# A change to a kernel

A Trainium2 kernel in Tile for eight cores. Each change is traced through the code before it is run; then its result is given, and at the end why.

## The inputs

From the reference program:

~~~python
D_MODEL = 1024
BATCH = 1
SEQ = 512
DEPTH = 1
D_MIX = D_MODEL
D_RNN = D_MIX // 2
RNN_BLOCKS = 8
RNN_BW = D_RNN // RNN_BLOCKS
CONV_W = 4
RG_C = 8.0
D_ATT = D_MIX - D_RNN
HEAD_DIM = 64
N_HEADS = D_ATT // HEAD_DIM
Q_BLOCK = 128
D_FF = 2816
N_IN = 2 * D_RNN + 3 * D_ATT
EPS = 1e-6
kernel_name = "hybrid_rglru_stickbreaking_macaron"
_drawn_inputs = setup_float32
def setup_float32(seed: int = 0) -> dict:
    key = jax.random.key(0)
    ks = jax.random.split(key, 24)
    f32 = jnp.float32
    def nrm(k, shape, scale):
        return jax.random.normal(k, shape, f32) * scale
    def gain(k, n):
        return 1.0 + 0.02 * jax.random.normal(k, (DEPTH, n), f32)
    a_base = jax.random.uniform(ks[13], (DEPTH, D_RNN), f32, 0.9, 0.999)
    s = a_base ** (1.0 / RG_C)
    rg_lambda = jnp.log(s) - jnp.log1p(-s)
    return {
        "x": nrm(ks[0], (BATCH, SEQ, D_MODEL), 1.0),
        "ffn1_norm": gain(ks[1], D_MODEL),
        "ffn1_w_gate": nrm(ks[2], (DEPTH, D_MODEL, D_FF), D_MODEL ** -0.5),
        "ffn1_w_up": nrm(ks[3], (DEPTH, D_MODEL, D_FF), D_MODEL ** -0.5),
        "ffn1_w_down": nrm(ks[4], (DEPTH, D_FF, D_MODEL), D_FF ** -0.5),
        "mix_norm": gain(ks[5], D_MODEL),
        "w_in": nrm(ks[6], (DEPTH, D_MODEL, N_IN), D_MODEL ** -0.5),
        "conv_w": nrm(ks[7], (DEPTH, CONV_W, D_RNN), CONV_W ** -0.5),
        "conv_b": nrm(ks[8], (DEPTH, D_RNN), 0.01),
        "rg_w_a": nrm(ks[9], (DEPTH, RNN_BLOCKS, RNN_BW, RNN_BW), RNN_BW ** -0.5),
        "rg_b_a": nrm(ks[10], (DEPTH, D_RNN), 0.01),
        "rg_w_x": nrm(ks[11], (DEPTH, RNN_BLOCKS, RNN_BW, RNN_BW), RNN_BW ** -0.5),
        "rg_b_x": nrm(ks[12], (DEPTH, D_RNN), 0.01),
        "rg_lambda": rg_lambda,
        "q_norm": gain(ks[14], HEAD_DIM),
        "k_norm": gain(ks[15], HEAD_DIM),
        "rnn_out_norm": gain(ks[16], D_RNN),
        "attn_out_norm": gain(ks[17], D_ATT),
        "w_out": nrm(ks[18], (DEPTH, D_MIX, D_MODEL), D_MIX ** -0.5),
        "ffn2_norm": gain(ks[19], D_MODEL),
        "ffn2_w_gate": nrm(ks[20], (DEPTH, D_MODEL, D_FF), D_MODEL ** -0.5),
        "ffn2_w_up": nrm(ks[21], (DEPTH, D_MODEL, D_FF), D_MODEL ** -0.5),
        "ffn2_w_down": nrm(ks[22], (DEPTH, D_FF, D_MODEL), D_FF ** -0.5),
    }
def setup_float32(seed=0):
    import zlib
    import numpy as np
    out = dict(_drawn_inputs(seed))
    spreads = {}
    factors = {'ffn1_norm': 5.355,
     'mix_norm': 2.892,
     'rg_b_a': 64.0,
     'rg_b_x': 64.0,
     'q_norm': 8.0,
     'k_norm': 8.0,
     'rnn_out_norm': 133.124,
     'attn_out_norm': 137.052,
     'ffn2_norm': 30.559,
     'conv_b': 6.765}
    for name, (base, spread) in spreads.items():
        noise = np.random.default_rng([zlib.crc32(name.encode()), seed]).standard_normal(out[name].shape)
        drawn = base * np.exp(spread * noise) if base else spread * noise
        out[name] = __import__('jax').numpy.asarray(drawn.astype(out[name].dtype))
    for name, factor in factors.items():
        out[name] = (out[name] * factor).astype(out[name].dtype)
    return out
def setup_inputs():
    return {k: jnp.asarray(v).astype(jnp.bfloat16) for k, v in setup_float32(0).items()}
~~~

## The kernel

This version passes the check below.

~~~python
import concourse.bass as bass
import concourse.tile as tile
from concourse import mybir
AF = mybir.ActivationFunctionType
ALU = mybir.AluOpType
BF = mybir.dt.bfloat16
F32 = mybir.dt.float32
HF = mybir.dt.float16
I32 = mybir.dt.int32
G8 = [list(range(8))]
EPS = 1e-6
NEG = -1e30
FCH = ((0, 128), (128, 128), (256, 96))
def input_shard_spec():
    s = ("core_a", "core_b", "hbm")
    col = (None, None, s)
    return {
        "ffn1_w_gate": col,
        "ffn1_w_up": col,
        "ffn1_w_down": (None, s, None),
        "ffn2_w_gate": col,
        "ffn2_w_up": col,
        "ffn2_w_down": (None, s, None),
        "conv_w": col,
        "conv_b": (None, s),
        "rg_w_a": (None, s, None, None),
        "rg_b_a": (None, s),
        "rg_w_x": (None, s, None, None),
        "rg_b_x": (None, s),
        "rg_lambda": (None, s),
    }
def kernel(tc, ins, outs):
    nc = tc.nc
    pid = nc.partition_id()
    out = outs[0][0]
    x = ins["x"][0]
    with tc.sbuf_pool(name="sb", bufs=1) as sb, tc.sbuf_pool(name="wk", bufs=2) as wk, tc.psum_pool(
        name="ps", bufs=8
    ) as pp:
        def S(shape, dt, name, tag=None):
            return sb.tile(shape, dt, name=name, tag=tag or name)
        def W(shape, dt, name, bufs=None):
            return wk.tile(shape, dt, name=name, bufs=bufs) if bufs else wk.tile(shape, dt, name=name)
        def PS(shape, dt=F32):
            return pp.tile(shape, dt, name="ps", tag="ps")
        xt = [S([128, 1024], BF, f"xt{t}") for t in range(4)]
        for t in range(2):
            nc.sync.dma_start(out=xt[t][:], in_=x[128 * t : 128 * t + 128, :])
        vec = S([41, 128], BF, "vec")
        nc.vector.memset(vec[:], 0.0)
        dq = nc.scalar
        dq.dma_start(out=vec[0:8, :], in_=ins["ffn1_norm"].rearrange("o (c p) -> (o c) p", p=128))
        dq.dma_start(out=vec[8:16, :], in_=ins["mix_norm"].rearrange("o (c p) -> (o c) p", p=128))
        dq.dma_start(out=vec[16:24, :], in_=ins["ffn2_norm"].rearrange("o (c p) -> (o c) p", p=128))
        dq.dma_start(out=vec[24:32, 0:64], in_=ins["rnn_out_norm"].rearrange("o (c p) -> (o c) p", p=64))
        dq.dma_start(out=vec[24:32, 64:128], in_=ins["attn_out_norm"].rearrange("o (c p) -> (o c) p", p=64))
        dq.dma_start(out=vec[32:33, 0:64], in_=ins["q_norm"][:, :])
        dq.dma_start(out=vec[32:33, 64:128], in_=ins["k_norm"][:, :])
        dq.dma_start(out=vec[33:37, 0:64], in_=ins["conv_w"][0])
        dq.dma_start(out=vec[37:38, 0:64], in_=ins["conv_b"][:, :])
        dq.dma_start(out=vec[38:39, 0:64], in_=ins["rg_b_a"][:, :])
        dq.dma_start(out=vec[39:40, 0:64], in_=ins["rg_b_x"][:, :])
        dq.dma_start(out=vec[40:41, 0:64], in_=ins["rg_lambda"][:, :])
        def load_ffn(pref):
            wg = S([128, 3, 8, 128], BF, pref + "g")
            wu = S([128, 3, 8, 128], BF, pref + "u")
            wd = S([128, 3, 1024], BF, pref + "d")
            return wg, wu, wd
        def dma_gu(pref, wg, wu, f):
            f0, fn = FCH[f]
            vg = ins[pref + "_w_gate"][0].rearrange("(c p) f -> p c f", p=128)
            vu = ins[pref + "_w_up"][0].rearrange("(c p) f -> p c f", p=128)
            nc.sync.dma_start(out=wg[:, f, :, 0:fn], in_=vg[:, :, f0 : f0 + fn])
            nc.sync.dma_start(out=wu[:, f, :, 0:fn], in_=vu[:, :, f0 : f0 + fn])
        def dma_d(pref, wd):
            v = ins[pref + "_w_down"][0]
            nc.sync.dma_start(out=wd[:, 0:2, :], in_=v[0:256, :].rearrange("(c p) d -> p c d", p=128))
            nc.sync.dma_start(out=wd[0:96, 2, :], in_=v[256:352, :])
        w1 = load_ffn("f1")
        w2 = load_ffn("f2")
        for f in range(3):
            dma_gu("ffn1", w1[0], w1[1], f)
        for t in range(2, 4):
            nc.sync.dma_start(out=xt[t][:], in_=x[128 * t : 128 * t + 128, :])
        dma_d("ffn1", w1[2])
        xo = S([64, 1024], BF, "xo")
        xh = x.rearrange("(h r s) d -> h r s d", h=2, r=8)
        for h in range(2):
            nc.sync.dma_start(
                out=xo[32 * h : 32 * h + 32, :],
                in_=xh[h, bass.ds(pid, 1), :, :].rearrange("o s d -> (o s) d"),
            )
        wi = S([128, 8, 5, 64], BF, "wi")
        w5 = ins["w_in"][0].rearrange("(c p) (g n) -> p c g n", p=128, g=5)
        for g in range(5):
            nc.sync.dma_start(out=wi[:, :, g, :], in_=w5[:, :, g, bass.ds(pid * 64, 64)])
        wax = S([64, 2, 64], BF, "wax")
        nc.sync.dma_start(out=wax[:, 0, :], in_=ins["rg_w_a"][0, 0])
        nc.sync.dma_start(out=wax[:, 1, :], in_=ins["rg_w_x"][0, 0])
        wo = S([128, 8, 1024], BF, "wo")
        nc.sync.dma_start(out=wo[0:64, :, :], in_=ins["w_out"][0, 0:512, :].rearrange("(c p) d -> p c d", p=64))
        nc.sync.dma_start(out=wo[64:128, :, :], in_=ins["w_out"][0, 512:1024, :].rearrange("(c p) d -> p c d", p=64))
        for f in range(3):
            dma_gu("ffn2", w2[0], w2[1], f)
        dma_d("ffn2", w2[2])
        gp = nc.gpsimd
        ident = S([128, 128], BF, "ident")
        identh = S([128, 128], HF, "identh")
        negm = S([128, 128], BF, "negm")
        bones512 = S([128, 2], BF, "bones512")
        ind64 = S([128, 2], BF, "ind64")
        onec = S([128, 1], BF, "onec")
        mhalf = S([128, 4], F32, "mhalf")
        ones32 = S([32, 128], F32, "ones32")
        zer = S([128, 512], F32, "zer")
        gp.memset(ident[:], 0.0)
        gp.affine_select(
            out=ident[:], in_=ident[:], compare_op=ALU.not_equal, fill=1.0, base=0, pattern=[[-1, 128]], channel_multiplier=1
        )
        gp.tensor_copy(identh[:], ident[:])
        gp.memset(mhalf[:], -0.5)
        gp.memset(negm[:], 0.0)
        gp.affine_select(
            out=negm[:], in_=negm[:], compare_op=ALU.is_gt, fill=NEG, base=0, pattern=[[-1, 128]], channel_multiplier=1
        )
        for t_, v_ in ((bones512, 1.0 / 512), (ind64, 1.0 / 64)):
            gp.memset(t_[:], 0.0)
            gp.memset(t_[0:64, 0:1], v_)
            gp.memset(t_[64:128, 1:2], v_)
        gp.memset(onec[:], 1.0 / 1024)
        gp.memset(ones32[:], 1.0)
        gp.memset(zer[:], 0.0)
        vps = PS([128, 48], BF)
        nc.tensor.transpose(vps[:, 0:41], vec[:], ident[0:41, 0:41])
        vc = S([128, 41], F32, "vc")
        nc.vector.tensor_copy(vc[:], vps[:, 0:41])
        gq = S([64, 1], F32, "gq")
        nc.vector.tensor_scalar(gq[:], vc[0:64, 32:33], 0.0625, None, ALU.mult)
        hb = S([64, 2], F32, "hb")
        nc.vector.tensor_scalar(hb[:], vc[0:64, 38:40], 0.5, None, ALU.mult)
        spl = S([64, 1], F32, "spl")
        nc.scalar.activation(out=spl[:], in_=vc[0:64, 40:41], func=AF.Softplus, scale=-1.0)
        c4 = S([64, 1], F32, "c4")
        nc.vector.tensor_scalar(c4[:], spl[:], 4.0, None, ALU.mult)
        nc4 = S([64, 1], F32, "nc4")
        nc.vector.tensor_scalar(nc4[:], spl[:], -4.0, None, ALU.mult)
        dg = S([64, 4, 64], BF, "dg")
        for t in range(4):
            gp.tensor_scalar(dg[:, t, :], ident[0:64, 0:64], vc[0:64, 33 + t : 34 + t], None, ALU.mult)
        def ffn_gu(w, rhs, hT, hsc):
            wg, wu, _ = w
            for f, (f0, fn) in enumerate(FCH):
                g = PS([128, 256])
                u = PS([128, 256])
                for c in range(8):
                    nc.tensor.matmul(g[0:fn, :], lhsT=wg[:, f, c, 0:fn], rhs=rhs(c), start=(c == 0), stop=(c == 7))
                for c in range(8):
                    nc.tensor.matmul(u[0:fn, :], lhsT=wu[:, f, c, 0:fn], rhs=rhs(c), start=(c == 0), stop=(c == 7))
                th = W([128, 256], F32, "th")
                nc.scalar.activation(out=th[0:fn, :], in_=g[0:fn, :], func=AF.Tanh, scale=0.5)
                sg = W([128, 256], F32, "sg")
                nc.vector.scalar_tensor_tensor(
                    out=sg[0:fn, :], in0=th[0:fn, :], scalar=1.0, in1=g[0:fn, :], op0=ALU.add, op1=ALU.mult
                )
                nc.vector.scalar_tensor_tensor(
                    out=hT[0:fn, f, :], in0=sg[0:fn, :], scalar=hsc, in1=u[0:fn, :], op0=ALU.mult, op1=ALU.mult
                )
        def ffn_down_rs(w, hT, tag, dt):
            wd = w[2]
            recs = []
            for pc in range(2):
                snd = S([128, 8, 4, 32], dt, f"snd{tag}{pc}", f"snd{tag[1:]}{pc}")
                rec = S([128, 8, 4, 32], dt, f"rec{tag}{pc}")
                for cp in range(2):
                    d = PS([128, 2, 256])
                    for ci in range(2):
                        c = pc * 4 + cp * 2 + ci
                        for f, (f0, fn) in enumerate(FCH):
                            nc.tensor.matmul(
                                d[:, ci, :],
                                lhsT=wd[0:fn, f, 128 * c : 128 * c + 128],
                                rhs=hT[0:fn, f, :],
                                start=(f == 0),
                                stop=(f == 2),
                            )
                    o_ = snd[:, :, cp * 2 : cp * 2 + 2, :].rearrange("p r c s -> p c r s")
                    i_ = d[:].rearrange("p c (r s) -> p c r s", r=8)
                    if cp == 0:
                        nc.vector.tensor_copy(o_, i_)
                    else:
                        nc.scalar.copy(o_, i_)
                with tc.collective(replica_groups=G8, shared_outs=[rec[:]], sems=1) as cc:
                    (rv,) = cc.sems
                    inc = cc.remote_dma_broadcast_einops(
                        rec[:].rearrange("p r c s -> p r (c s)"),
                        snd[:].rearrange("p r c s -> p r (c s)"),
                        remote_sem=rv,
                        rearrange="R P S F -> S P R F",
                    )
                    cc.wait_inc(rv, inc, acquire=[rec[:]])
                recs.append(rec)
            acc = PS([128, 8, 32])
            for pc in range(2):
                for r in range(8):
                    nc.tensor.matmul(
                        acc[:, 4 * pc : 4 * pc + 4, :], lhsT=ident[:], rhs=recs[pc][:, r, :, :], start=(r == 0), stop=(r == 7)
                    )
            return acc
        def norm_ag(xr_, gcol, tag):
            sq = W([128, 8, 32], BF, "sq")
            nc.vector.tensor_tensor(out=sq[:], in0=xr_[:], in1=xr_[:], op=ALU.mult)
            xg = W([128, 8, 32], F32, "xg")
            gp.tensor_tensor(
                out=xg[:], in0=xr_[:], in1=vc[:, gcol : gcol + 8].unsqueeze(2).to_broadcast([128, 8, 32]), op=ALU.mult
            )
            ss = PS([32, 1])
            for c in range(8):
                nc.tensor.matmul(ss[:], lhsT=sq[:, c, :], rhs=onec[:], start=(c == 0), stop=(c == 7))
            e = W([32, 1], F32, "e32")
            nc.vector.tensor_scalar(e[:], ss[:], EPS, None, ALU.add)
            r1 = W([32, 1], F32, "r32")
            gp.tensor_tensor(out=r1[:], in0=e[:], in1=mhalf[0:32, 0:1], op=ALU.pow)
            dr = W([32, 32], F32, "dr32")
            nc.vector.tensor_scalar(dr[:], ident[0:32, 0:32], r1[:], None, ALU.mult)
            r = PS([128, 32])
            nc.tensor.matmul(r[:], lhsT=ones32[:], rhs=dr[:], start=True, stop=True)
            xn = S([128, 8, 32], HF, f"xn{tag}")
            nc.vector.tensor_tensor(out=xn[:], in0=xg[:], in1=r[:].unsqueeze(1).to_broadcast([128, 8, 32]), op=ALU.mult)
            xa = S([128, 8, 8, 32], HF, f"xa{tag}")
            gather(xa[:].rearrange("p r c s -> p r (c s)"), xn[:].rearrange("p c s -> p (c s)"), xa[:])
            return xa
        def gather(o_, i_, whole):
            with tc.collective(replica_groups=G8, shared_outs=[whole], sems=1) as cc:
                (rv,) = cc.sems
                inc = cc.remote_dma_broadcast_einops(o_, i_, remote_sem=rv, repeat="R P F -> S P R F")
                cc.wait_inc(rv, inc, acquire=[whole])
        xT = [S([128, 8, 256], HF, f"xT{h}") for h in range(2)]
        junk = S([128, 1024], BF, "junk")
        ssx = S([128, 4], F32, "ssx")
        def prep_x(h):
            for t in (2 * h, 2 * h + 1):
                nc.scalar.activation(out=junk[:], in_=xt[t][:], func=AF.Square, accum_out=ssx[:, t : t + 1])
                rr = W([128, 1], F32, "rr")
                rq = W([128, 1], F32, "rq")
                nc.vector.tensor_scalar(rq[:], ssx[:, t : t + 1], 1.0 / 1024, EPS, ALU.mult, ALU.add)
                gp.tensor_tensor(out=rr[:], in0=rq[:], in1=mhalf[:, 0:1], op=ALU.pow)
                xs = W([128, 1024], HF, "xs")
                nc.vector.tensor_scalar(xs[:], xt[t][:], rr[:], None, ALU.mult)
                for cq in range(2):
                    tp = PS([128, 4, 128], HF)
                    for ci in range(4):
                        c = cq * 4 + ci
                        nc.tensor.transpose(tp[:, ci, :], xs[:, 128 * c : 128 * c + 128], identh[:])
                    for ci in range(4):
                        c = cq * 4 + ci
                        dst = xT[h][:, c, (t % 2) * 128 : (t % 2) * 128 + 128]
                        if ci % 2 == 0:
                            nc.vector.tensor_scalar(dst, tp[:, ci, :], vc[:, c : c + 1], None, ALU.mult)
                        else:
                            nc.scalar.activation(out=dst, in_=tp[:, ci, :], func=AF.Copy, scale=vc[:, c : c + 1])
        x1 = [S([128, 8, 32], F32, f"x1{h}") for h in range(2)]
        x2 = [S([128, 8, 32], F32, f"x2{h}") for h in range(2)]
        xoT = S([128, 8, 64], BF, "xoT")
        hT1 = [S([128, 3, 256], HF, f"hT1{h}") for h in range(2)]
        hT2 = [S([128, 3, 256], BF, f"hT2{h}") for h in range(2)]
        xbuf = S([64, 515], HF, "xbuf")
        nc.vector.memset(xbuf[:, 0:3], 0.0)
        kT = S([64, 512], HF, "kT")
        qT = S([64, 512], HF, "qT")
        vS = S([128, 4, 64], HF, "vS")
        Sx = [S([128, 513], F32, f"Sx{t}") for t in range(2)]
        gp.memset(Sx[1][:, 512:513], 1.0)
        hst = S([64, 512], F32, "hst")
        ysnd = [S([128, 8, 32], BF, f"ysnd{h}") for h in range(2)]
        yrec = [S([128, 8, 32], BF, f"yrec{h}") for h in range(2)]
        def mixer(h, xa):
            s0 = 256 * h
            pq = PS([128, 256])
            px = PS([128, 256])
            for c in range(8):
                nc.tensor.matmul(pq[:], lhsT=wi[:, c, 2:4, :], rhs=xa[:, :, c, :], start=(c == 0), stop=(c == 7))
            for c in range(8):
                nc.tensor.matmul(px[:], lhsT=wi[:, c, 0:2, :], rhs=xa[:, :, c, :], start=(c == 0), stop=(c == 7))
            pv = PS([64, 256])
            for c in range(8):
                nc.tensor.matmul(pv[:], lhsT=wi[:, c, 4, :], rhs=xa[:, :, c, :], start=(c == 0), stop=(c == 7))
            vT = W([64, 256], HF, "vT")
            nc.scalar.copy(vT[:], pv[:])
            pvt = PS([128, 2, 64], HF)
            for t in range(2):
                nc.tensor.transpose(pvt[:, t, :], vT[:, 128 * t : 128 * t + 128], identh[0:64, 0:64])
            nc.vector.tensor_copy(vS[:, 2 * h : 2 * h + 2, :], pvt[:])
            sqk = W([128, 256], BF, "sqk")
            nc.scalar.activation(out=sqk[:], in_=pq[:], func=AF.Square)
            st = PS([128, 2, 2])
            for t in range(2):
                nc.tensor.matmul(st[:, t, :], lhsT=sqk[:, 128 * t : 128 * t + 128], rhs=ind64[:], start=True, stop=True)
            e4 = W([128, 4], F32, "e4")
            nc.vector.tensor_scalar(e4[:], st[:].rearrange("p t a -> p (t a)"), EPS, None, ALU.add)
            rst = W([128, 2, 2], F32, "rst")
            gp.tensor_tensor(out=rst[:].rearrange("p t a -> p (t a)"), in0=e4[:], in1=mhalf[:], op=ALU.pow)
            rkw = W([128, 2, 64], HF, "rkw")
            nc.vector.tensor_copy(rkw[:], rst[:, :, 1:2].to_broadcast([128, 2, 64]))
            rkb = PS([64, 256])
            for t in range(2):
                nc.tensor.matmul(rkb[:, 128 * t : 128 * t + 128], lhsT=rkw[:, t, :], rhs=identh[:], start=True, stop=True)
            kg = W([64, 256], F32, "kg")
            nc.scalar.activation(out=kg[:], in_=pq[64:128, :], func=AF.Copy, scale=vc[64:128, 32:33])
            nc.vector.tensor_scalar(qT[:, s0 : s0 + 256], pq[0:64, :], gq[:], None, ALU.mult)
            nc.vector.tensor_tensor(out=kT[:, s0 : s0 + 256], in0=kg[:], in1=rkb[:], op=ALU.mult)
            ya = PS([128, 256])
            for t in range(2):
                i = 2 * h + t
                n = 128 * (i + 1)
                z = PS([128, 512])
                nc.tensor.matmul(
                    z[:, 0:n], lhsT=qT[:, 128 * i : 128 * i + 128], rhs=kT[:, 0:n], start=True, stop=False, skip_group_check=True
                )
                nc.tensor.matmul(
                    z[:, n - 128 : n], lhsT=ident[:], rhs=negm[:], start=False, stop=True, skip_group_check=True
                )
                P_ = W([128, 512], F32, "P_")
                nc.scalar.activation(out=P_[:, 0:n], in_=z[:, 0:n], func=AF.Tanh, scale=rst[:, t, 0:1])
                nc.vector.tensor_scalar(P_[:, 0:n], P_[:, 0:n], -0.5, 0.5, ALU.mult, ALU.add)
                nc.vector.tensor_tensor_scan(
                    out=Sx[t][:, 0:n][:, ::-1],
                    data0=P_[:, 0:n][:, ::-1],
                    data1=zer[:, 0:n],
                    initial=1.0,
                    op0=ALU.mult,
                    op1=ALU.add,
                )
                if n < 512:
                    nc.vector.memset(Sx[t][:, n : n + 1], 1.0)
                w_ = W([128, 512], HF, "w_")
                nc.vector.tensor_tensor(out=w_[:, 0:n], in0=Sx[t][:, 1 : n + 1], in1=Sx[t][:, 0:n], op=ALU.subtract)
                wp = PS([128, 4, 128], HF)
                for j in range(i + 1):
                    nc.tensor.transpose(wp[:, j, :], w_[:, 128 * j : 128 * j + 128], identh[:])
                wT = W([128, 4, 128], HF, "wT")
                nc.scalar.copy(wT[:, 0 : i + 1, :], wp[:, 0 : i + 1, :])
                for j in range(i + 1):
                    nc.tensor.matmul(
                        ya[64:128, 128 * t : 128 * t + 128], lhsT=vS[:, j, :], rhs=wT[:, j, :], start=(j == 0), stop=(j == i)
                    )
            nc.vector.tensor_copy(ysnd[h][64:128, :, :], ya[64:128, :].rearrange("p (r s) -> p r s", r=8))
            nc.vector.tensor_copy(xbuf[:, 3 + s0 : 3 + s0 + 256], px[0:64, :])
            gt = W([64, 256], F32, "gt", bufs=1)
            nc.scalar.copy(gt[:], px[64:128, :])
            pc = PS([64, 256])
            for t in range(4):
                nc.tensor.matmul(pc[:], lhsT=dg[:, t, :], rhs=xbuf[:, s0 + t : s0 + t + 256], start=(t == 0), stop=(t == 3))
            xc = W([64, 256], HF, "xc", bufs=1)
            nc.vector.tensor_scalar(xc[:], pc[:], vc[0:64, 37:38], None, ALU.add)
            pg = PS([64, 2, 256])
            for k in range(2):
                nc.tensor.matmul(pg[:, k, :], lhsT=wax[:, k, :], rhs=xc[:], start=True, stop=True)
            tr = W([64, 256], F32, "tr", bufs=1)
            ti = W([64, 256], F32, "ti", bufs=1)
            nc.scalar.activation(out=tr[:], in_=pg[:, 0, :], func=AF.Tanh, bias=hb[:, 0:1], scale=0.5)
            nc.scalar.activation(out=ti[:], in_=pg[:, 1, :], func=AF.Tanh, bias=hb[:, 1:2], scale=0.5)
            tt = W([64, 256], F32, "tt", bufs=1)
            nc.scalar.activation(out=tt[:], in_=tr[:], func=AF.Tanh, bias=c4[:], scale=c4[:])
            aa = W([64, 256], F32, "aa", bufs=1)
            nc.scalar.activation(out=aa[:], in_=tr[:], func=AF.Exp, bias=nc4[:], scale=nc4[:])
            a2 = W([64, 256], F32, "a2", bufs=1)
            nc.scalar.activation(out=a2[:], in_=aa[:], func=AF.Square)
            vv = W([64, 256], F32, "vv", bufs=1)
            nc.vector.scalar_tensor_tensor(out=vv[:], in0=a2[:], scalar=1.0, in1=tt[:], op0=ALU.add, op1=ALU.mult)
            yy = W([64, 256], F32, "yy", bufs=1)
            nc.vector.tensor_scalar(yy[:].bitcast(I32), vv[:].bitcast(I32), -0.5, 1597463007.0, ALU.mult, ALU.add)
            mm = W([64, 256], F32, "mm", bufs=1)
            n1 = W([64, 256], F32, "n1", bufs=1)
            for it in range(2):
                nc.vector.tensor_tensor(out=mm[:], in0=yy[:], in1=vv[:], op=ALU.mult)
                nc.vector.scalar_tensor_tensor(out=n1[:], in0=mm[:], scalar=-0.5, in1=yy[:], op0=ALU.mult, op1=ALU.mult)
                o_, m_ = (yy, yy) if it == 0 else (mm, mm)
                nc.vector.scalar_tensor_tensor(out=o_[:], in0=n1[:], scalar=1.5, in1=m_[:], op0=ALU.add, op1=ALU.mult)
            ix = W([64, 256], F32, "ix", bufs=1)
            nc.vector.scalar_tensor_tensor(out=ix[:], in0=ti[:], scalar=1.0, in1=xc[:], op0=ALU.add, op1=ALU.mult)
            bb = W([64, 256], F32, "bb", bufs=1)
            nc.vector.scalar_tensor_tensor(out=bb[:], in0=mm[:], scalar=0.5, in1=ix[:], op0=ALU.mult, op1=ALU.mult)
            nc.vector.tensor_tensor_scan(
                out=hst[:, s0 : s0 + 256],
                data0=aa[:],
                data1=bb[:],
                initial=(0.0 if h == 0 else hst[:, s0 - 1 : s0]),
                op0=ALU.mult,
                op1=ALU.add,
            )
            s2 = W([64, 256], F32, "s2", bufs=1)
            nc.scalar.activation(out=s2[:], in_=gt[:], func=AF.Square, scale=0.044715**0.5)
            pcu = W([64, 256], F32, "pcu", bufs=1)
            nc.vector.scalar_tensor_tensor(out=pcu[:], in0=s2[:], scalar=1.0, in1=gt[:], op0=ALU.add, op1=ALU.mult)
            thg = W([64, 256], F32, "thg", bufs=1)
            nc.scalar.activation(out=thg[:], in_=pcu[:], func=AF.Tanh, scale=0.7978845608028654)
            gg = W([64, 256], F32, "gg", bufs=1)
            nc.vector.scalar_tensor_tensor(out=gg[:], in0=thg[:], scalar=1.0, in1=gt[:], op0=ALU.add, op1=ALU.mult)
            nc.vector.scalar_tensor_tensor(
                out=ysnd[h][0:64, :, :],
                in0=gg[:].rearrange("p (r s) -> p r s", r=8),
                scalar=0.5,
                in1=hst[:, s0 : s0 + 256].rearrange("p (r s) -> p r s", r=8),
                op0=ALU.mult,
                op1=ALU.mult,
            )
            with tc.collective(replica_groups=G8, shared_outs=[yrec[h][:]], sems=1) as cc:
                (rv,) = cc.sems
                inc = cc.remote_dma_broadcast_einops(
                    yrec[h][:], ysnd[h][:], remote_sem=rv, rearrange="R P S F -> S P R F"
                )
                cc.wait_inc(rv, inc, acquire=[yrec[h][:]])
        def wout(h):
            y = yrec[h]
            sq = W([128, 8, 32], BF, "sqy")
            nc.vector.tensor_tensor(out=sq[:], in0=y[:], in1=y[:], op=ALU.mult)
            yg = W([128, 8, 32], F32, "yg")
            gp.tensor_tensor(
                out=yg[:], in0=y[:], in1=vc[:, 24:32].unsqueeze(2).to_broadcast([128, 8, 32]), op=ALU.mult
            )
            ss = PS([32, 2])
            for c in range(8):
                nc.tensor.matmul(ss[:], lhsT=sq[:, c, :], rhs=bones512[:], start=(c == 0), stop=(c == 7))
            e = W([32, 2], F32, "e2")
            nc.vector.tensor_scalar(e[:], ss[:], EPS, None, ALU.add)
            r1 = W([32, 2], F32, "r2")
            gp.tensor_tensor(out=r1[:], in0=e[:], in1=mhalf[0:32, 0:2], op=ALU.pow)
            r = PS([128, 32])
            dr = W([32, 2, 32], F32, "dr2")
            for k in range(2):
                nc.vector.tensor_scalar(dr[:, k, :], ident[0:32, 0:32], r1[:, k : k + 1], None, ALU.mult)
                nc.tensor.matmul(r[64 * k : 64 * k + 64, :], lhsT=ones32[:, 0:64], rhs=dr[:, k, :], start=True, stop=True)
            yn = W([128, 8, 32], HF, "yn")
            nc.vector.tensor_tensor(out=yn[:], in0=yg[:], in1=r[:].unsqueeze(1).to_broadcast([128, 8, 32]), op=ALU.mult)
            po = PS([128, 8, 32])
            for c in range(8):
                for R in range(8):
                    nc.tensor.matmul(
                        po[:, c, :], lhsT=wo[:, R, 128 * c : 128 * c + 128], rhs=yn[:, R, :], start=(R == 0), stop=(R == 7)
                    )
            nc.vector.tensor_tensor(out=x2[h][:], in0=po[:], in1=x1[h][:], op=ALU.add)
        xa1 = [None, None]
        xa2 = [None, None]
        for h in range(2):
            prep_x(h)
            ffn_gu(w1, lambda c: xT[h][:, c, :], hT1[h], 1.0 / 64)
            if h == 0:
                tp = PS([128, 8, 64], BF)
                for c in range(8):
                    nc.tensor.transpose(tp[:, c, :], xo[:, 128 * c : 128 * c + 128], ident[0:64, 0:64])
                nc.vector.tensor_copy(xoT[:], tp[:])
            acc = ffn_down_rs(w1, hT1[h], f"a{h}", HF)
            nc.vector.scalar_tensor_tensor(
                out=x1[h][:], in0=acc[:], scalar=16.0, in1=xoT[:, :, 32 * h : 32 * h + 32], op0=ALU.mult, op1=ALU.add
            )
            xa1[h] = norm_ag(x1[h], 8, f"m{h}")
            mixer(h, xa1[h])
            wout(h)
            xa2[h] = norm_ag(x2[h], 16, f"f{h}")
        for h in range(2):
            ffn_gu(w2, lambda c: xa2[h][:, :, c, :], hT2[h], 1.0)
            acc = ffn_down_rs(w2, hT2[h], f"b{h}", BF)
            x3 = W([128, 2, 4, 32], BF, "x3")
            fp = PS([128, 2, 128], BF)
            for k in range(2):
                nc.vector.scalar_tensor_tensor(
                    out=x3[:, k, :, :], in0=acc[:, k::2, :], scalar=0.25, in1=x2[h][:, k::2, :], op0=ALU.mult, op1=ALU.add
                )
                nc.tensor.transpose(fp[:, k, :], x3[:, k, :, :], ident[:])
            fin = S([128, 256], BF, f"fin{h}")
            nc.scalar.copy(fin[:], fp[:].rearrange("p k d -> p (k d)"))
            fall = S([128, 8, 256], BF, f"fall{h}", f"xT{h}")
            gather(fall[:], fin[:], fall[:])
            ov = out[256 * h : 256 * h + 256, :].rearrange("(r s) (c e) -> c s r e", r=8, c=4)
            for c in range(4):
                eng = nc.sync if c % 2 == 0 else nc.scalar
                eng.dma_start(
                    out=ov[c], in_=fall[32 * c : 32 * c + 32, :, :]
                )
~~~

## The check

Each version is built for the chip and then run in the instruction-level simulator with its race detector on. The run must end, and the outputs must be finite and agree with the reference within bounds. A version can fail by a data race, a semaphore race, a deadlock, NaN or inf, wrong values, a read of memory that it has not written, or a refusal by the build. The simulator fills memory that was never written with NaN and refuses most reads of bytes that still belong to an earlier tile. Tile gives a tile its slot at its first write; tiles of one tag take their slots in the order in which the code first writes them, while other ready work may be reordered; a deadlock over slots is found when the kernel is built.

## Change 1, to the kernel above

~~~diff
--- before.py
+++ after.py
@@ -31,7 +31,7 @@
     }
 def kernel(tc, ins, outs):
     nc = tc.nc
-    pid = nc.partition_id()
+    pid = nc.sync.partition_id()
     out = outs[0][0]
     x = ins["x"][0]
     with tc.sbuf_pool(name="sb", bufs=1) as sb, tc.sbuf_pool(name="wk", bufs=2) as wk, tc.psum_pool(
@@ -43,66 +43,74 @@
             return wk.tile(shape, dt, name=name, bufs=bufs) if bufs else wk.tile(shape, dt, name=name)
         def PS(shape, dt=F32):
             return pp.tile(shape, dt, name="ps", tag="ps")
+        ld = nc.sync.dma_start
         xt = [S([128, 1024], BF, f"xt{t}") for t in range(4)]
-        for t in range(2):
-            nc.sync.dma_start(out=xt[t][:], in_=x[128 * t : 128 * t + 128, :])
         vec = S([41, 128], BF, "vec")
         nc.vector.memset(vec[:], 0.0)
-        dq = nc.scalar
-        dq.dma_start(out=vec[0:8, :], in_=ins["ffn1_norm"].rearrange("o (c p) -> (o c) p", p=128))
-        dq.dma_start(out=vec[8:16, :], in_=ins["mix_norm"].rearrange("o (c p) -> (o c) p", p=128))
-        dq.dma_start(out=vec[16:24, :], in_=ins["ffn2_norm"].rearrange("o (c p) -> (o c) p", p=128))
-        dq.dma_start(out=vec[24:32, 0:64], in_=ins["rnn_out_norm"].rearrange("o (c p) -> (o c) p", p=64))
-        dq.dma_start(out=vec[24:32, 64:128], in_=ins["attn_out_norm"].rearrange("o (c p) -> (o c) p", p=64))
-        dq.dma_start(out=vec[32:33, 0:64], in_=ins["q_norm"][:, :])
-        dq.dma_start(out=vec[32:33, 64:128], in_=ins["k_norm"][:, :])
-        dq.dma_start(out=vec[33:37, 0:64], in_=ins["conv_w"][0])
-        dq.dma_start(out=vec[37:38, 0:64], in_=ins["conv_b"][:, :])
-        dq.dma_start(out=vec[38:39, 0:64], in_=ins["rg_b_a"][:, :])
-        dq.dma_start(out=vec[39:40, 0:64], in_=ins["rg_b_x"][:, :])
-        dq.dma_start(out=vec[40:41, 0:64], in_=ins["rg_lambda"][:, :])
-        def load_ffn(pref):
-            wg = S([128, 3, 8, 128], BF, pref + "g")
-            wu = S([128, 3, 8, 128], BF, pref + "u")
-            wd = S([128, 3, 1024], BF, pref + "d")
-            return wg, wu, wd
-        def dma_gu(pref, wg, wu, f):
-            f0, fn = FCH[f]
-            vg = ins[pref + "_w_gate"][0].rearrange("(c p) f -> p c f", p=128)
-            vu = ins[pref + "_w_up"][0].rearrange("(c p) f -> p c f", p=128)
-            nc.sync.dma_start(out=wg[:, f, :, 0:fn], in_=vg[:, :, f0 : f0 + fn])
-            nc.sync.dma_start(out=wu[:, f, :, 0:fn], in_=vu[:, :, f0 : f0 + fn])
-        def dma_d(pref, wd):
+        def load_x(t):
+            ld(out=xt[t][:], in_=x[128 * t : 128 * t + 128, :])
+        def tiles_ffn(pref):
+            return S([128, 8, 352], BF, pref + "g"), S([128, 8, 352], BF, pref + "u"), S([128, 3, 1024], BF, pref + "d")
+        def load_gu(pref, w, q):
+            v = ins[pref + ("_w_gate", "_w_up")[q % 2]][0].rearrange("(c p) f -> p c f", p=128)
+            c0 = 4 * (q // 2)
+            return ld(out=w[q % 2][:, c0 : c0 + 4, :], in_=v[:, c0 : c0 + 4, :])
+        def load_d(pref, w, q):
             v = ins[pref + "_w_down"][0]
-            nc.sync.dma_start(out=wd[:, 0:2, :], in_=v[0:256, :].rearrange("(c p) d -> p c d", p=128))
-            nc.sync.dma_start(out=wd[0:96, 2, :], in_=v[256:352, :])
-        w1 = load_ffn("f1")
-        w2 = load_ffn("f2")
-        for f in range(3):
-            dma_gu("ffn1", w1[0], w1[1], f)
-        for t in range(2, 4):
-            nc.sync.dma_start(out=xt[t][:], in_=x[128 * t : 128 * t + 128, :])
-        dma_d("ffn1", w1[2])
+            if q == 0:
+                return ld(out=w[2][:, 0:2, :], in_=v[0:256, :].rearrange("(c p) d -> p c d", p=128))
+            return ld(out=w[2][0:96, 2, :], in_=v[256:352, :])
+        def load_wo(q):
+            v = ins["w_out"][0, 512 * (q % 2) : 512 * (q % 2) + 512, :].rearrange("(c p) d -> p c d", p=64)
+            c0 = 4 * (q // 2)
+            return ld(out=wo[64 * (q % 2) : 64 * (q % 2) + 64, c0 : c0 + 4, :], in_=v[:, c0 : c0 + 4, :])
+        def after(d, *insts):
+            for i in insts:
+                tc.add_manual_dep(
+                    d.ins,
+                    i.ins.name,
+                    mybir.DependencyInfo(mybir.DependencyClass.Sync, mybir.DependencyReason.DATA),
+                    reason="load order",
+                )
+        w1 = tiles_ffn("f1")
+        w2 = tiles_ffn("f2")
+        wi = S([128, 8, 5, 64], BF, "wi")
+        wo = S([128, 8, 1024], BF, "wo")
+        wax = S([64, 2, 64], BF, "wax")
         xo = S([64, 1024], BF, "xo")
+        load_x(0)
+        load_x(1)
+        load_gu("ffn1", w1, 0)
+        ld(out=vec[0:8, :], in_=ins["ffn1_norm"].rearrange("o (c p) -> (o c) p", p=128))
+        load_gu("ffn1", w1, 1)
+        ld(out=vec[8:16, :], in_=ins["mix_norm"].rearrange("o (c p) -> (o c) p", p=128))
+        ld(out=vec[16:24, :], in_=ins["ffn2_norm"].rearrange("o (c p) -> (o c) p", p=128))
+        load_gu("ffn1", w1, 2)
+        ld(out=vec[24:32, 0:64], in_=ins["rnn_out_norm"].rearrange("o (c p) -> (o c) p", p=64))
+        ld(out=vec[24:32, 64:128], in_=ins["attn_out_norm"].rearrange("o (c p) -> (o c) p", p=64))
+        load_gu("ffn1", w1, 3)
+        ld(out=vec[32:33, 0:64], in_=ins["q_norm"][:, :])
+        ld(out=vec[32:33, 64:128], in_=ins["k_norm"][:, :])
+        ld(out=vec[33:37, 0:64], in_=ins["conv_w"][0])
+        load_x(2)
+        load_x(3)
+        ld(out=vec[37:38, 0:64], in_=ins["conv_b"][:, :])
+        ld(out=vec[38:39, 0:64], in_=ins["rg_b_a"][:, :])
+        load_d("ffn1", w1, 0)
+        ld(out=vec[39:40, 0:64], in_=ins["rg_b_x"][:, :])
+        ld(out=vec[40:41, 0:64], in_=ins["rg_lambda"][:, :])
+        load_d("ffn1", w1, 1)
         xh = x.rearrange("(h r s) d -> h r s d", h=2, r=8)
         for h in range(2):
-            nc.sync.dma_start(
-                out=xo[32 * h : 32 * h + 32, :],
-                in_=xh[h, bass.ds(pid, 1), :, :].rearrange("o s d -> (o s) d"),
-            )
-        wi = S([128, 8, 5, 64], BF, "wi")
+            ld(out=xo[32 * h : 32 * h + 32, :], in_=xh[h, bass.ds(pid, 1), :, :].rearrange("o s d -> (o s) d"))
         w5 = ins["w_in"][0].rearrange("(c p) (g n) -> p c g n", p=128, g=5)
-        for g in range(5):
-            nc.sync.dma_start(out=wi[:, :, g, :], in_=w5[:, :, g, bass.ds(pid * 64, 64)])
-        wax = S([64, 2, 64], BF, "wax")
-        nc.sync.dma_start(out=wax[:, 0, :], in_=ins["rg_w_a"][0, 0])
-        nc.sync.dma_start(out=wax[:, 1, :], in_=ins["rg_w_x"][0, 0])
-        wo = S([128, 8, 1024], BF, "wo")
-        nc.sync.dma_start(out=wo[0:64, :, :], in_=ins["w_out"][0, 0:512, :].rearrange("(c p) d -> p c d", p=64))
-        nc.sync.dma_start(out=wo[64:128, :, :], in_=ins["w_out"][0, 512:1024, :].rearrange("(c p) d -> p c d", p=64))
-        for f in range(3):
-            dma_gu("ffn2", w2[0], w2[1], f)
-        dma_d("ffn2", w2[2])
+        for g in (2, 3, 0, 1, 4):
+            ld(out=wi[:, :, g, :], in_=w5[:, :, g, bass.ds(pid * 64, 64)])
+        ld(out=wax[:, 0, :], in_=ins["rg_w_a"][0, 0])
+        ld(out=wax[:, 1, :], in_=ins["rg_w_x"][0, 0])
+        late = [lambda q=q: load_wo(q) for q in range(4)]
+        late += [lambda q=q: load_gu("ffn2", w2, q) for q in range(4)]
+        late += [lambda q=q: load_d("ffn2", w2, q) for q in range(2)]
         gp = nc.gpsimd
         ident = S([128, 128], BF, "ident")
         identh = S([128, 128], HF, "identh")
@@ -130,34 +138,39 @@
         gp.memset(onec[:], 1.0 / 1024)
         gp.memset(ones32[:], 1.0)
         gp.memset(zer[:], 0.0)
-        vps = PS([128, 48], BF)
-        nc.tensor.transpose(vps[:, 0:41], vec[:], ident[0:41, 0:41])
         vc = S([128, 41], F32, "vc")
-        nc.vector.tensor_copy(vc[:], vps[:, 0:41])
+        g1c = S([128, 8], F32, "g1c")
+        vps0 = PS([128, 8], BF)
+        nc.tensor.transpose(vps0[:], vec[0:8, :], ident[0:8, 0:8])
+        nc.vector.tensor_copy(g1c[:], vps0[:])
+        def param_cols():
+            vps = PS([128, 48], BF)
+            nc.tensor.transpose(vps[:, 0:41], vec[:], ident[0:41, 0:41])
+            nc.vector.tensor_copy(vc[:], vps[:, 0:41])
+            nc.vector.tensor_scalar(gq[:], vc[0:64, 32:33], 0.0625, None, ALU.mult)
+            nc.vector.tensor_scalar(hb[:], vc[0:64, 38:40], 0.5, None, ALU.mult)
+            nc.scalar.activation(out=spl[:], in_=vc[0:64, 40:41], func=AF.Softplus, scale=-1.0)
+            nc.vector.tensor_scalar(c4[:], spl[:], 4.0, None, ALU.mult)
+            nc.vector.tensor_scalar(nc4[:], spl[:], -4.0, None, ALU.mult)
+            for t in range(4):
+                gp.tensor_scalar(dg[:, t, :], ident[0:64, 0:64], vc[0:64, 33 + t : 34 + t], None, ALU.mult)
         gq = S([64, 1], F32, "gq")
-        nc.vector.tensor_scalar(gq[:], vc[0:64, 32:33], 0.0625, None, ALU.mult)
         hb = S([64, 2], F32, "hb")
-        nc.vector.tensor_scalar(hb[:], vc[0:64, 38:40], 0.5, None, ALU.mult)
         spl = S([64, 1], F32, "spl")
-        nc.scalar.activation(out=spl[:], in_=vc[0:64, 40:41], func=AF.Softplus, scale=-1.0)
         c4 = S([64, 1], F32, "c4")
-        nc.vector.tensor_scalar(c4[:], spl[:], 4.0, None, ALU.mult)
         nc4 = S([64, 1], F32, "nc4")
-        nc.vector.tensor_scalar(nc4[:], spl[:], -4.0, None, ALU.mult)
         dg = S([64, 4, 64], BF, "dg")
-        for t in range(4):
-            gp.tensor_scalar(dg[:, t, :], ident[0:64, 0:64], vc[0:64, 33 + t : 34 + t], None, ALU.mult)
-        def ffn_gu(w, rhs, hT, hsc):
+        def ffn_gu(w, rhs, hT, hsc, loads=()):
             wg, wu, _ = w
             for f, (f0, fn) in enumerate(FCH):
                 g = PS([128, 256])
                 u = PS([128, 256])
                 for c in range(8):
-                    nc.tensor.matmul(g[0:fn, :], lhsT=wg[:, f, c, 0:fn], rhs=rhs(c), start=(c == 0), stop=(c == 7))
+                    nc.tensor.matmul(g[0:fn, :], lhsT=wg[:, c, f0 : f0 + fn], rhs=rhs(c), start=(c == 0), stop=(c == 7))
                 for c in range(8):
-                    nc.tensor.matmul(u[0:fn, :], lhsT=wu[:, f, c, 0:fn], rhs=rhs(c), start=(c == 0), stop=(c == 7))
+                    nc.tensor.matmul(u[0:fn, :], lhsT=wu[:, c, f0 : f0 + fn], rhs=rhs(c), start=(c == 0), stop=(c == 7))
                 th = W([128, 256], F32, "th")
-                nc.scalar.activation(out=th[0:fn, :], in_=g[0:fn, :], func=AF.Tanh, scale=0.5)
+                m_ = nc.scalar.activation(out=th[0:fn, :], in_=g[0:fn, :], func=AF.Tanh, scale=0.5)
                 sg = W([128, 256], F32, "sg")
                 nc.vector.scalar_tensor_tensor(
                     out=sg[0:fn, :], in0=th[0:fn, :], scalar=1.0, in1=g[0:fn, :], op0=ALU.add, op1=ALU.mult
@@ -165,6 +178,8 @@
                 nc.vector.scalar_tensor_tensor(
                     out=hT[0:fn, f, :], in0=sg[0:fn, :], scalar=hsc, in1=u[0:fn, :], op0=ALU.mult, op1=ALU.mult
                 )
+                for l_ in loads[2 * f : 2 * f + 2]:
+                    after(l_(), m_)
         def ffn_down_rs(w, hT, tag, dt):
             wd = w[2]
             recs = []
@@ -251,13 +266,12 @@
                     for ci in range(4):
                         c = cq * 4 + ci
                         nc.tensor.transpose(tp[:, ci, :], xs[:, 128 * c : 128 * c + 128], identh[:])
-                    for ci in range(4):
-                        c = cq * 4 + ci
-                        dst = xT[h][:, c, (t % 2) * 128 : (t % 2) * 128 + 128]
-                        if ci % 2 == 0:
-                            nc.vector.tensor_scalar(dst, tp[:, ci, :], vc[:, c : c + 1], None, ALU.mult)
-                        else:
-                            nc.scalar.activation(out=dst, in_=tp[:, ci, :], func=AF.Copy, scale=vc[:, c : c + 1])
+                    nc.vector.tensor_tensor(
+                        out=xT[h][:, 4 * cq : 4 * cq + 4, (t % 2) * 128 : (t % 2) * 128 + 128],
+                        in0=tp[:],
+                        in1=g1c[:, 4 * cq : 4 * cq + 4].unsqueeze(2).to_broadcast([128, 4, 128]),
+                        op=ALU.mult,
+                    )
         x1 = [S([128, 8, 32], F32, f"x1{h}") for h in range(2)]
         x2 = [S([128, 8, 32], F32, f"x2{h}") for h in range(2)]
         xoT = S([128, 8, 64], BF, "xoT")
@@ -291,7 +305,10 @@
                 nc.tensor.transpose(pvt[:, t, :], vT[:, 128 * t : 128 * t + 128], identh[0:64, 0:64])
             nc.vector.tensor_copy(vS[:, 2 * h : 2 * h + 2, :], pvt[:])
             sqk = W([128, 256], BF, "sqk")
-            nc.scalar.activation(out=sqk[:], in_=pq[:], func=AF.Square)
+            gate_ld[h] = nc.scalar.activation(out=sqk[:], in_=pq[:], func=AF.Square)
+            if h == 0:
+                for l_ in late[0:4]:
+                    after(l_(), gate_ld[0])
             st = PS([128, 2, 2])
             for t in range(2):
                 nc.tensor.matmul(st[:, t, :], lhsT=sqk[:, 128 * t : 128 * t + 128], rhs=ind64[:], start=True, stop=True)
@@ -338,7 +355,10 @@
                 for j in range(i + 1):
                     nc.tensor.transpose(wp[:, j, :], w_[:, 128 * j : 128 * j + 128], identh[:])
                 wT = W([128, 4, 128], HF, "wT")
-                nc.scalar.copy(wT[:, 0 : i + 1, :], wp[:, 0 : i + 1, :])
+                m_ = nc.scalar.copy(wT[:, 0 : i + 1, :], wp[:, 0 : i + 1, :])
+                if h == 0:
+                    for l_ in late[4 + 4 * t : 8 + 4 * t]:
+                        after(l_(), m_)
                 for j in range(i + 1):
                     nc.tensor.matmul(
                         ya[64:128, 128 * t : 128 * t + 128], lhsT=vS[:, j, :], rhs=wT[:, j, :], start=(j == 0), stop=(j == i)
@@ -440,11 +460,13 @@
                     )
             nc.vector.tensor_tensor(out=x2[h][:], in0=po[:], in1=x1[h][:], op=ALU.add)
         xa1 = [None, None]
+        gate_ld = [None, None]
         xa2 = [None, None]
         for h in range(2):
             prep_x(h)
             ffn_gu(w1, lambda c: xT[h][:, c, :], hT1[h], 1.0 / 64)
             if h == 0:
+                param_cols()
                 tp = PS([128, 8, 64], BF)
                 for c in range(8):
                     nc.tensor.transpose(tp[:, c, :], xo[:, 128 * c : 128 * c + 128], ident[0:64, 0:64])
~~~

### Trace

1. The diff, in order.
 - `pid` comes from `nc.sync.partition_id()`.
 - Start-up loads all go through `ld = nc.sync.dma_start`. `dq`, `load_ffn`, `dma_gu` and `dma_d` go; `load_x`, `tiles_ffn`, `load_gu`, `load_d`, `load_wo` and `after` arrive.
 - The gate and up weights become `[128, 8, 352]` in place of `[128, 3, 8, 128]`.
 - The ten loads of `wo` and `w2` become lambdas in `late`.
 - A tile `g1c` [128, 8] F32 and a PSUM tile `vps0` [128, 8] BF (tag `ps`) are new; the rest of the parameter work moves into `param_cols()`.
 - `ffn_gu` gains `loads=()` and new weight indices.
 - `prep_x` replaces four scaled evacuations by one `tensor_tensor` with `g1c`.
 - `mixer` issues `late` loads behind `sqk` and two `wT` copies.
 - `gate_ld` is created and `param_cols()` is called after the first `ffn_gu`.

2. Does any other engine use `pid`? It occurs in `bass.ds(pid, 1)` for `xo` and `bass.ds(pid * 64, 64)` for `wi`. Both loads go through `ld`, which is the sync queue. A value held only on that engine therefore reaches every user.

3. Do the new loads fill what the matmuls read? `load_gu` q=0 gives gate with c0=0, q=1 up with c0=0, q=2 gate with c0=4, q=3 up with c0=4. So chunks 0:4 and 4:8 of each tile, all 352 columns, are written. Reads are `wg[:, c, f0 : f0 + fn]`: columns 0:128, 128:256 and 256:352, the last exactly at the edge. Row 128c+p lands in chunk c, partition p, as in `rhs(c)`. `load_d` covers `wd[:, 0:2]` and `wd[0:96, 2]`; the reader uses `wd[0:fn, f]`, with fn=96 at f=2. Every byte read is written.

4. Parameter rows. Rows 0:8, 8:16, 16:24, 24:32 in two column halves, 32 in two halves, 33:37, 37, 38, 39 and 40 all still appear. The columns 64:128 of rows 33 to 40 come from the `memset`, which precedes every load in program order, so Tile orders each load after it. The full-`vec` transpose reads 41 written rows.

5. The early transpose: `nc.tensor.transpose(vps0[:], vec[0:8, :], ident[0:8, 0:8])`. The input is 8 by 128 and the output 128 by 8, BF on both sides, with 16 bytes per partition and an even run. The PSUM page of the Trainium skill says a transpose of 2-byte elements writes pairs as aligned words, which an even, unit-step run satisfies. `ident` is built by gpsimd above this line. Only the load of rows 0:8 and the memset feed it, and other rows are disjoint partitions. `g1c[p, c]` becomes ffn1_norm[128c+p], which equals the former `vc[:, c]`.

6. The new evacuation in `prep_x`. The output is `xT[h][:, 4cq:4cq+4, 128-column half]`, shape [128, 4, 128]; `tp` is [128, 4, 128] HF in PSUM; the third operand is `g1c[:, 4cq:4cq+4]` broadcast along the last dimension. First trip: h=0, t=0, cq=0, chunks 0:4, columns 0:128. Last: h=1, t=3, cq=1, chunks 4:8, columns 128:256. Every xT byte is covered. Is the instruction legal? It has one PSUM input and one SBUF input; the PSUM page limits a VectorE instruction to one PSUM tensor, which holds. The output is in SBUF, so the 4-byte PSUM write rule does not apply. All start at partition 0. The product per element matches the old one.

7. Are `vc` and its derivatives used before `param_cols()`? Traced order for h=0: `prep_x` uses only `g1c`; `ffn_gu` uses no `vc`; then `param_cols()`. Next users are `norm_ag` (`vc[:, 8:16]`), `mixer` (`gq`, `hb`, `c4`, `nc4`, `dg`, `vc`) and `wout`, all later. The closure names `gq` to `dg` are bound below the definition of `param_cols` but above its call. For h=1, `prep_x` again needs only `g1c`. This closes.

8. PSUM slots, tag `ps`, 8 buffers. `vps0` is first; each half-token tile of `prep_x(0)` then takes one, four in all; `ffn_gu` takes six. `vps` follows, then the `xoT` transpose. `vps` has one writer and one reader, neither waiting on a later tile of the tag, so its slot is released by a VectorE copy. `vps` waits on small parameter loads issued before the gated ones, so no waiting cycle over slots forms.

9. The deferred loads. `late` has 4 `wo`, 4 gate/up and 2 down entries. Mixer 0 issues 0:4 behind `sqk`; t=0 issues 4:8; t=1 asks for 8:12, which yields 8:10. All ten run once, only for h=0. Defaults `q=q` bind the values. `load_wo`: q=0 fills partitions 0:64, chunks 0:4; q=1 64:128, 0:4; q=2 and q=3 chunks 4:8. Rows 512*(q%2)+64c+p match the old layout. `wout(0)` reads `wo` after mixer 0 in program order, and `ffn_gu(w2, ...)` follows both halves, so each read is traced after its writer.

10. Can the added dependency close a cycle? `after(l_(), m_)` names the load as the from-instruction and the ScalarE instruction as the to-instruction, class `Sync`. If the load waits for `m_`, it is traced later than `m_`, so the edge agrees with program order. The sync queue then holds behind it only other late loads and output stores; the loads that `sqk` needs (`xt`, `vec`, `wi`, `xo`, `w1`) were traced earlier. If the edge ran the other way, `m_` would wait on a load that has no predecessor among computing instructions: slower, yet acyclic. Which engine issues the collective's broadcast is not printed, but the first-half reduction precedes `sqk` in the trace. In neither direction is a data edge removed, since Tile still derives those.

11. Names and space. `gate_ld` is assigned before the loop that calls `mixer`, so `gate_ld[h] = ...` finds it. In `mixer`, `m_` is used at once and rebound later in the Newton loop without harm. No use of `dq` or the removed helpers is left. Four weight tiles shrink from 6144 to 5632 bytes per partition, and `g1c` adds little; no space limit is nearer. `fall` shares the tag `xT{h}` as before, at 4096 bytes each.

12. Weighing: layouts, coverage, operand legality and first writes all close. The riskiest new access is the `wo` and `w2` reads from loads gated in mixer 0, closed by the calls traced inside `mixer(0)` ahead of `wout(0)` and the second FFN. What remains is how the builder takes the manual `Sync` edge. The forecast is a pass.

Verdict before the run: it passes the check (chance of passing: 87 in 100).

### Result

The version passed the check.

## Why change 1 passed

A near version read memory that it had not written, or went out of bounds:

~~~text
concourse.bass_interp.WorkerFailure: Worker process crashed during simulation: 2 (exit code 1), 3 (exit code 1), 4 (exit code 1), 5 (exit code 1), 6 (exit code 1), 7 (exit code 1), 8 (exit code 1)
Worker 2 raised RuntimeError: Attempt to read data for sbuf tensor wo_118 (id: 18) accessed memory that's uninitialized
(The other workers' errors are in this exception's `raised`, and on stderr.)
~~~

From that version to this one:

~~~diff
--- before.py
+++ after.py
@@ -307,4 +307,7 @@
             sqk = W([128, 256], BF, "sqk")
             gate_ld[h] = nc.scalar.activation(out=sqk[:], in_=pq[:], func=AF.Square)
+            if h == 0:
+                for l_ in late[0:4]:
+                    after(l_(), gate_ld[0])
             st = PS([128, 2, 2])
             for t in range(2):
@@ -353,5 +356,8 @@
                     nc.tensor.transpose(wp[:, j, :], w_[:, 128 * j : 128 * j + 128], identh[:])
                 wT = W([128, 4, 128], HF, "wT")
-                nc.scalar.copy(wT[:, 0 : i + 1, :], wp[:, 0 : i + 1, :])
+                m_ = nc.scalar.copy(wT[:, 0 : i + 1, :], wp[:, 0 : i + 1, :])
+                if h == 0:
+                    for l_ in late[4 + 4 * t : 8 + 4 * t]:
+                        after(l_(), m_)
                 for j in range(i + 1):
                     nc.tensor.matmul(
@@ -459,5 +465,5 @@
         for h in range(2):
             prep_x(h)
-            ffn_gu(w1, lambda c: xT[h][:, c, :], hT1[h], 1.0 / 64, loads=late[0:4] if h else ())
+            ffn_gu(w1, lambda c: xT[h][:, c, :], hT1[h], 1.0 / 64)
             if h == 0:
                 param_cols()
@@ -472,7 +478,4 @@
             xa1[h] = norm_ag(x1[h], 8, f"m{h}")
             mixer(h, xa1[h])
-            if h == 0:
-                for l_ in late[4:]:
-                    after(l_(), gate_ld[0])
             wout(h)
             xa2[h] = norm_ag(x2[h], 16, f"f{h}")
~~~

The weakest place was the ten deferred loads. Tile orders a read only after writes traced before it, so each `late` lambda must be called ahead of the first read of its bytes.

In the near version `late[0:4]`, the four `load_wo` calls, stood in `ffn_gu(..., loads=late[0:4] if h else ())`, so they were issued only at h=1. `wout(0)`, traced in the h=0 trip, reads `wo[:, R, 128 * c : 128 * c + 128]` for all eight R. Nothing had written `wo`, and worker 2 stopped with "sbuf tensor wo_118 ... uninitialized". The message names the tensor; the matmul in `wout` is its only reader.

Here `if h == 0: for l_ in late[0:4]: after(l_(), gate_ld[0])` stands inside `mixer`, called just before `wout(h)`. The four calls fill both partition halves and chunks 0:4 and 4:8. The six `w2` loads follow at the `wT` copies of t=0 (four) and t=1 (two), before the second FFN loop. The near version already issued those six at h=0, after `mixer`, so moving them did not decide the case.

The rule comes from the code and the message. The earlier kernel loaded `wo` unconditionally at the start.

On a chip. No chip run of this version is shown, and a pass in the simulator leaves that open.

The trace in hindsight. Step 9 decided it: it counted the calls and placed them before `wout(0)`. In step 8, "each half-token tile of `prep_x(0)` then takes one, four in all; `ffn_gu` takes six. `vps` follows" is right in count, and "neither waiting on a later tile of the tag, so its slot is released by a VectorE copy" is sound too. Step 10 left the direction of `add_manual_dep` open and argued both ways; the printed lines do not fix it, and the pass shows only that the edge, as the builder takes it, closes no cycle in the build or the run. The pass also settles, in the simulator, the operands of steps 5 and 6.

To carry over. When up-front loads become deferred calls under a loop condition, trace for the first trip that every call stands before the first read of its buffer, since a manual dependency does not supply a missing write.
